# A change to a kernel

A Trainium2 kernel in raw Bass. Each change is traced through the code before it is run; then its result is given, and at the end why.

## The inputs

From the reference program:

~~~python
D_MODEL = 1024
BATCH = 1
SEQ = 512
DEPTH = 2
HEAD_DIM = 64
N_A_LAYERS = DEPTH // 2
N_B_LAYERS = DEPTH - N_A_LAYERS
MEM_LEN = 256
MEM_HEADS = 4
MEM_W = MEM_HEADS * HEAD_DIM
CONV_W = D_MODEL - MEM_W
CONV_K = 31
NSA_HEADS = (D_MODEL - MEM_W) // HEAD_DIM
NSA_W = NSA_HEADS * HEAD_DIM
NSA_KV_GROUPS = 2
HEADS_PER_GROUP = NSA_HEADS // NSA_KV_GROUPS
CMP_L = 32
CMP_STRIDE = 16
CMP_HID = 256
SEL_L = 64
N_SEL = 16
WIN = 512
Q_BLOCK = 128
D_FF = 4 * D_MODEL
KV_W = 6 * NSA_KV_GROUPS * HEAD_DIM
A_IN_W = 2 * CONV_W + MEM_W
B_IN_W = NSA_W + MEM_W + 3 * NSA_HEADS
DEPTH_2 = 1
RWKV_HEADS = 8
RWKV_WIDTH = RWKV_HEADS * HEAD_DIM
ATT_Q_HEADS = 8
ATT_KV_HEADS = 2
ATT_GROUP = ATT_Q_HEADS // ATT_KV_HEADS
ATT_WIDTH = ATT_Q_HEADS * HEAD_DIM
KV_WIDTH = ATT_KV_HEADS * HEAD_DIM
WINDOW = 128
BLOCK = 128
DECAY_LORA = 32
ICLR_LORA = 32
GATE_LORA = 96
D_FF_2 = 2816
N_BRANCH = 2
RMS_EPS = 1e-6
GN_EPS = 64e-5
ATT_COLS = ATT_WIDTH + 2 * KV_WIDTH
DEPTH_3 = 1
CHUNK = 64
def setup_inputs(seed=0):
    out = dict(first_inputs(seed))
    for name, value in second_inputs(seed + 1).items():
        if name != "x":
            out[name + "_2"] = value
    for name, value in third_inputs(seed + 2).items():
        if name != "x":
            out[name + "_3"] = value
    return out
def setup_inputs(seed=0):
    import zlib
    import numpy as np
    out = dict(_drawn_inputs(seed))
    spreads = {}
    factors = {'b_gate_b': 8.0, 'cmp_pe_k': 3.62, 'b_ada_3': 4.495, 'ssm_d_3': 5.839, 'b_glu_3': 6.192}
    for name, (base, spread) in spreads.items():
        noise = np.random.default_rng([zlib.crc32(name.encode()), seed]).standard_normal(out[name].shape)
        drawn = base * np.exp(spread * noise) if base else spread * noise
        out[name] = __import__('jax').numpy.asarray(drawn.astype(out[name].dtype))
    for name, factor in factors.items():
        out[name] = (out[name] * factor).astype(out[name].dtype)
    return out
~~~

## The kernel

This version passes the check below. Parts that the changes do not touch are left out, as marked.

~~~python
from contextlib import ExitStack
from typing import Callable, NamedTuple
import numpy as np
import concourse.bass as bass
from concourse import mybir
F = mybir.dt.float32
R = mybir.dt.float32r
I32 = mybir.dt.int32
ALU = mybir.AluOpType
ACT = mybir.ActivationFunctionType
AX = mybir.AxisListType
MUL, ADD, SUB, MAX, MIN = ALU.mult, ALU.add, ALU.subtract, ALU.max, ALU.min
# ... lines 13 to 15 left out
        self.sem, self.by, self.n, self.of = sem, by, 0, {}
        self.named = set()
    def up(self, *name):
        self.n += self.by
        if name:
            self.mark(*name)
        return self.sem, self.by
    def mark(self, *name):
        assert name not in self.named, name
        self.named.add(name)
        self.of[name] = self.n
    def at(self, *name):
        return self.sem, (self.of.get(name, 0) if Clock.draft else self.of[name])
# ... lines 29 to 32 left out
class Ring:
    def __init__(self, tiles, former=None, at=0):
        self.former, self.at = former, at
        self.tiles, self.keys, self.n, self.given, self.slot = tiles, [], 0, {}, {}
    def take(self, *key):
        i, m = self.n, len(self.tiles)
        self.n += 1
        if Clock.draft:
            self.keys.append(key)
            self.slot[key] = self.tiles[i % m]
        assert self.keys[i] == key
        free = (None, 0) if i < m else self.given.get(self.keys[i - m], (None, 0))
        if i < m and self.former:
            free = self.former.last_of(self.at + i)
        assert Clock.draft or i < m or free[1], self.keys[i - m]
        return self.slot[key], free
# ... lines 49 to 53 left out
    def of(self, *key):
        return self.slot.get(key, self.tiles[0]) if Clock.draft else self.slot[key]
    def give(self, clock, *key):
        up = clock.up(*key)
        self.given[key] = clock.now()
        return up
    def also(self, clock, *key):
        self.given[key] = clock.now()
# ... lines 62 to 64 left out
    def then_inc(self, sem, by):
        return self
# ... lines 67 to 70 left out
    def wait_ge(self, sem, v):
        if v > self.met.get(id(sem), 0):
            self.met[id(sem)] = v
            if self.eng is not None:
                self.eng.wait_ge(sem, v)
# ... lines 76 to 88 left out
    def f(self, out, src, func, bias=None, scale=1.0, accum=None):
        if self.eng is None:
            return IDLE
        kw = {} if accum is None else {"accum_out": accum}
        if bias is not None:
            kw["bias"] = bias
        return self.eng.activation(out, src, func, scale=scale, **kw)
class Vec(Seq):
    def tt(self, out, a, b, op):
        return IDLE if self.eng is None else self.eng.tensor_tensor(out, a, b, op)
# ... lines 99 to 104 left out
    def stt(self, out, a, s, b, op0, op1):
        return IDLE if self.eng is None else self.eng.scalar_tensor_tensor(out, a, s, b, op0, op1)
# ... lines 107 to 137 left out
class Net:
# ... lines 139 to 143 left out
        self.P, self.C, self.D, self.G = Clock(sem("pe")), Clock(sem("act")), Clock(sem("dve")), Clock(sem("pool"))
        banks = [ctx.enter_context(nc.psum_tensor(f"bank{i}", [128, 512], F)) for i in range(8)]
        self.ps, self.po = Ring(banks[0:6]), Ring(banks[6:8])
# ... lines 147 to 157 left out
        self.rb = sb("rb", [128, 512])
# ... lines 159 to 164 left out
        self.sq = Ring([sb(f"sq{i}", [128, 512]) for i in range(2)])
        self.mods, self.mc, self.macc = sb("mods", [128, 48]), sb("mc", [128, 8]), sb("macc", [128, 512])
        self.act_base = -(-nc.sbuf_base // 32) * 32
        self.ah, self.al = sb("ah", [128, 8, 512], R), sb("al", [128, 8, 512], R)
# ... lines 169 to 187 left out
    def tiles_at(self, base, end, shapes, rounded=()):
# ... lines 189 to 210 left out
    def load(self, kind, src, kt, nw, after, gain=None):
# ... lines 212 to 216 left out
    def slab(self, W, r0, kt, c0, nw, after=None, gain=None):
# ... lines 218 to 221 left out
        hi, lo = (t[j % self.NSPL][:, 0:kt * nw].rearrange("p (k n) -> p k n", k=kt) for t in (self.whi, self.wlo))
# ... lines 223 to 232 left out
    def sync(self, s):
        for i, (kind, src, kt, nw, after, gain) in enumerate(self.loads):
# ... lines 235 to 240 left out
            dst = self.raw[slot][:, 0:kt * nw].rearrange("p (k n) -> p k n", k=kt)
# ... lines 242 to 250 left out
        for i, (kind, src, kt, nw, after, gain) in enumerate(self.loads):
# ... lines 252 to 275 left out
    def lin(self, e, name, W, r0, kt, cols, act, ready=None, staggered=True, after=None,
            between=None, gain=None, start=0, behind=None, ahead=None, held=None, unread=0):
        P = self.P
        per = 2048 // (kt * 128) if kt in (1, 2, 4, 8) else 2
        n = start
        while n < len(cols):
# ... lines 282 to 287 left out
            for turn in ([list(range(m))] if staggered and n == 0 else [[i] for i in range(m)]):
# ... lines 289 to 296 left out
                for k in range(kt):
                    ah, al = act(k)
# ... lines 299 to 313 left out
    def lin_opening(self, e, parts, act, high, low, order=range(8), unread=0):
        P, rows, slabs = self.P, [], []
# ... lines 316 to 323 left out
        for k in order:
            ah, al = act(k)
# ... lines 326 to 337 left out
    def lin_tok(self, e, name, W, r0, kt, c0, nw, act, nt, ready=None, between=None, gain=None, after=None,
                amid=None):
        P = self.P
# ... lines 341 to 346 left out
        for k0 in range(0, kt, step):
# ... lines 348 to 353 left out
            for k, t in order:
                ah, al = act(k0 + k, t)
                if ready:
                    e.wait_ge(*ready(k0 + k))
                end = k0 + k == kt - 1
# ... lines 359 to 371 left out
        bank, free = self.ps.take(name, "sum")
# ... lines 373 to 378 left out
        bank, free = self.ps.take(name, "sum")
# ... lines 380 to 392 left out
    def warm(self, a, func):
        a.wait_ge(*self.C.now())
        a.f(self.sm[:, 63:64], self.ones[:, 0:1], func).then_inc(*self.C.up())
    def root_act(self, a, name, n, d, eps, after, ring=None):
# ... lines 397 to 420 left out
    def running_sum_pe(self, e, name, after, ring=None):
        bank, free = (ring or self.ps).take(name, "sum")
# ... lines 423 to 425 left out
    def roots_pe(self, e, name, after, by_token, ring=None):
# ... lines 427 to 461 left out
    def tiles_act(self, a, name, nxt):
        for n in range(8):
            if nxt and not nxt.late:
                self.part_act(a, nxt.name, n, nxt.gain, self.D.at(name, "x", n), nxt.used)
            elif nxt and n == 7:
                for k in range(7):
                    self.part_act(a, nxt.name, k, nxt.gain, self.D.at(name, "x", k), nxt.used)
            self.tile_squares_act(a, name, n)
        if nxt and nxt.late:
            self.part_act(a, nxt.name, 7, nxt.gain, self.D.at(name, "x", 7), nxt.used)
    def tiles_dve(self, d, name, n, nxt):
        if 0 < n < 7:
            self.tile_squares_dve(d, name, n - 1)
            if nxt and not nxt.late:
                self.part_dve(d, nxt.name, n - 1, nxt.gain)
        if n == 7:
            if nxt:
                for k in range(8) if nxt.late else (6, 7):
                    self.part_dve(d, nxt.name, k, nxt.gain)
            for k in (6, 7):
                self.tile_squares_dve(d, name, k)
    def scaled_dve(self, d, name, x, gain, kt, n, hi, lo, free, bias=None, amid=None):
        D = self.D
        def low(k):
            d.wait_ge(*self.C.at(name, "hi", k))
            d.wait_ge(*free)
            s = self.scr.of(name, k)[:, 0:n]
            if bias is None:
                d.tt(lo(k), s, hi(k).bitcast(F), SUB).then_inc(*self.scr.give(D, name, k))
            else:
                d.stt(lo(k), s, bias(k), hi(k).bitcast(F), ADD, SUB).then_inc(*self.scr.give(D, name, k))
# ... lines 493 to 504 left out
    def high_act(self, a, name, kt, n, hi, free, bias=None, amid=None):
# ... lines 506 to 515 left out
    def headnorm_roots_act(self, a, name, src, nt, ready, ss, sq, scale=1.0 / 64, eps=None):
        C = self.C
# ... lines 518 to 535 left out
        D = self.D
# ... lines 537 to 563 left out
    def stream(self, e, bank, n, cols=None):
# ... lines 565 to 568 left out
        bank, free = self.nsa_b.take(name, "cs", qi)
# ... lines 570 to 577 left out
        bank, free = self.nsa_t.take(name, "cs turned", qi)
# ... lines 579 to 592 left out
        D, nm = self.D, self.cmp_s[:, 0, :]
        bank = self.nsa_b.of(name, "cs", qi)[:, 0:384].rearrange("p (h n) -> p h n", h=12)
        d.wait_ge(*self.P.at(name, "cs", qi))
        d.red(nm, bank, MAX, negate=True).then_inc(*D.up())
# ... lines 597 to 600 left out
        D = self.D
# ... lines 602 to 616 left out
    def attention_pe(self, e, name, units, T, ready, streams={}, blocks=0, lag=0, rings=None):
        P, (sr, tr) = self.P, rings or (self.ps, self.ps)
        for s in range(len(units) // 2 + 3 + lag):
# ... lines 620 to 665 left out
            for j in range(len(pair[0][1]["v"]) if pair else 0):
                for i, u in pair:
# ... lines 668 to 670 left out
                    end = j == len(u["v"]) - 1
# ... lines 672 to 676 left out
        for free in (*sr.last(4), *tr.last(2)) if rings else ():
            e.wait_ge(*free)
    def attention_act(self, a, name, units, T, out, blocks=0, lag=0, rings=None):
        C, (sr, tr) = self.C, rings or (self.ps, self.ps)
# ... lines 681 to 711 left out
        D, (sr, tr) = self.D, rings or (self.ps, self.ps)
# ... lines 713 to 840 left out
    def mem_units(self, l, qm, h0, pair0):
        units = []
        for h, qt in self.head_pairs(4):
            hs = slice(64 * (h % 2), 64 * (h % 2) + 64)
            units.append(dict(
                q=qm[hs, h // 2, 128 * qt:128 * qt + 128], k=self.mk[l][hs, h // 2, :], nk=256, masks=[],
                scale=None, v=[(self.mv[l][:, j, 64 * h:64 * h + 64], 128) for j in range(2)],
# ... lines 848 to 853 left out
        P, C, D = self.P, self.C, self.D
# ... lines 855 to 869 left out
        bank, free = self.ps.take("cv", j)
# ... lines 871 to 899 left out
        D, last = self.D, [None, None]
# ... lines 901 to 934 left out
        bank, free = self.po.take("xin", "opening")
# ... lines 936 to 941 left out
        P, C, D = self.P, self.C, self.D
# ... lines 943 to 994 left out
    def conformer_act(self, a):
        P, C, D = self.P, self.C, self.D
# ... lines 997 to 1006 left out
        for k in range(8):
            a.wait_ge(*self.x_in[k].at("x"))
            a.f(self.ah[:, k, :], self.x[:, k, :], ACT.Copy, scale=self.p("norm_mix_g0", k)).then_inc(
                *C.up("n0", "hi", k))
        acc = self.po.of("xin", "squares")
        a.f(acc[:, :], self.x[:, 0, :], ACT.Square).then_inc(*C.up("xin", "xsq", 0))
        for k in range(1, 8):
            sq, free = self.sq.take("xin", "xsq", k)
            a.wait_ge(*free)
            a.f(sq[:, :], self.x[:, k, :], ACT.Square).then_inc(*C.up("xin", "xsq", k))
# ... lines 1017 to 1047 left out
        for t in range(4):
            a.wait_ge(*P.at("aq", t))
            a.wait_ge(*D.at("n0", "rt"))
            a.f(self.aq[:, t, :], self.ps.of("aq", t)[:, 0:256], ACT.Copy, scale=self.rt[:, t:t + 1]).then_inc(*self.ps.give(C, "aq", t))
# ... lines 1052 to 1071 left out
        def out(a, pr, bank):
            a.f(self.ah[:, 6 + pr, :], bank[:, :], ACT.Copy).then_inc(*C.up("mem0", "o", pr))
        a.wait_ge(*P.at("used", "mem"))
# ... lines 1075 to 1081 left out
        for j in range(6):
# ... lines 1083 to 1085 left out
            a.f(s[:, :], self.cv[:, j, :], ACT.Silu, scale=self.p("a_ln_g", j), bias=self.p("a_ln_b", j)).then_inc(
                *C.up())
            a.wait_ge(*C.now())
            a.f(self.ah[:, j, :], s[:, :], ACT.Copy).then_inc(*C.up("silu", j))
# ... lines 1090 to 1092 left out
    def mean_act(self, a, name, kt, after):
        a.wait_ge(*self.P.at(name, "sum"))
        a.wait_ge(*after)
        a.f(self.rb[:, :], self.ps.of(name, "sum")[:, :], ACT.Copy, scale=-1.0 / (128 * kt)).then_inc(
            *self.ps.give(self.C, name, "sum"))
    def conformer_dve(self, d):
        P, C, D = self.P, self.C, self.D
# ... lines 1100 to 1107 left out
        for k in range(1, 8):
            d.wait_ge(*C.at("xin", "xsq", k))
            d.wait_ge(*D.now())
            d.tt(self.rb[:, :] if k == 7 else acc[:, :], acc[:, :], self.sq.of("xin", "xsq", k)[:, :], ADD).then_inc(
# ... lines 1112 to 1116 left out
        def rooted(name, key, n, j):
# ... lines 1118 to 1120 left out
            d.tt(s[:, :], self.ps.of(name, n)[:, :], self.rb[:, :], MUL).then_inc(*self.ps.give(D, name, n))
# ... lines 1122 to 1169 left out
        def out(d, pr):
            d.wait_ge(*C.at("mem0", "o", pr))
            d.tt(self.al[:, 6 + pr, :], self.po.of("mem0", "o", pr)[:, :], self.ah[:, 6 + pr, :].bitcast(F),
                 SUB).then_inc(*self.po.give(D, "mem0", "o", pr))
        d.wait_ge(*P.at("used", "mem"))
# ... lines 1175 to 1182 left out
        for k in range(6):
            d.wait_ge(*C.at("cvvar", "sq", k))
            d.tt(self.cv[:, k, :], self.cv[:, k, :], self.rb[:, :], MUL).then_inc(*D.up("cvvar", "normed", k))
        D.mark("out0", "rb free")
        for j in range(6):
            d.wait_ge(*C.at("silu", j))
            d.tt(self.al[:, j, :], self.sq.of("silu", j)[:, :], self.ah[:, j, :].bitcast(F), SUB).then_inc(
# ... lines 1190 to 1192 left out
    def centre_dve(self, d, name, dst, src, tiles):
        for k in tiles:
            d.wait_ge(*self.P.at(name, "sum"))
            d.wait_ge(*self.C.at(name, "sum"))
            d.tt(dst[:, k, :], src[:, k, :], self.rb[:, :], ADD).then_inc(*self.D.up(name, "centred", k))
    def residual_dve(self, d, name, scale, nxt=None, squares=True):
        for n in range(8):
            d.wait_ge(*self.P.at(name, n))
            d.stt(self.x[:, n, :], self.ps.of(name, n)[:, :], scale(n), self.x[:, n, :], MUL, ADD).then_inc(
                *self.ps.give(self.D, name, n))
            self.D.mark(name, "x", n)
            if squares:
                self.tiles_dve(d, name, n, nxt)
# ... lines 1206 to 1216 left out
        bank, free = self.ps.take("ada", n)
# ... lines 1218 to 1223 left out
        D = self.D
# ... lines 1225 to 1247 left out
    def mlp_pe(self, e, name, gate, up, down, nt, T, ada, between=None, opening=None, last=None):
        normed = lambda k: self.D.at(f"n{name}", k)
        groups = self.mlp_groups(nt)
        def first(g):
            for p0 in range(0, len(groups[g]), 2):
                if opening and g == p0 == 0:
                    opening([((name, kind, 0, 0), 0, W[0], [W[1], W[1] + 128])
                             for kind, W in (("gate", gate), ("value", up))])
                    continue
                for kind, W in (("gate", gate), ("value", up)):
                    if W is not None:
                        later = (lambda: [normed(3 if opening else 7)]) if g or (gate and p0) else None
                        cols = [W[1] + 128 * c for c in groups[g][p0:p0 + 2]]
# ... lines 1261 to 1263 left out
        def second(g):
            u, end = g % 2, last and g == len(groups) - 1
            self.lin(e, (name, "down", g), down, 512 * g, len(groups[g]), [128 * n for n in range(8)],
                     lambda k: (T["hh"][:, u, k, :], T["hl"][:, u, k, :]),
                     lambda k: self.D.at(name, "h", g, k), False,
                     behind=(lambda n: self.sums_behind_pe(e, last, n)) if end else None)
        for g in range(len(groups) + 1):
            if g < len(groups):
                first(g)
                if g == len(groups) - 1:
                    self.P.mark("used", name)
                if ada:
                    self.ada_pe(e)
            if g:
                second(g - 1)
                if ada and g < len(groups):
                    self.ada_pe(e)
    def relu_act(self, a, name, T, g, p0):
        for i in range(p0, p0 + 2):
            gt = T["gt"][i][:, :]
            a.wait_ge(*self.D.at(name, "relu", g, i))
            if g > 1:
                a.wait_ge(*self.P.at((name, "down", g - 2), 7))
            a.f(T["hh"][:, g % 2, i, :], gt, ACT.Square).then_inc(*self.C.up())
            a.wait_ge(*self.C.now())
            a.f(gt, gt, ACT.Square).then_inc(*self.C.up(name, "hh", g, i))
    def relu_dve(self, d, name, T, g, p0):
        for i in range(p0, p0 + 2):
# ... lines 1292 to 1295 left out
            d.stt(T["gt"][i][:, :], self.ps.of(*key)[:, :], 0.0, self.rb[:, :], MAX, MUL).then_inc(
                *self.ps.give(self.D, *key))
            self.D.mark(name, "relu", g, i)
        for i in range(p0, p0 + 2):
            d.wait_ge(*self.C.at(name, "hh", g, i))
            d.tt(T["hl"][:, g % 2, i, :], T["gt"][i][:, :], T["hh"][:, g % 2, i, :].bitcast(F), SUB).then_inc(
                *self.D.up(name, "h", g, i))
    def gated_act(self, a, name, T, g, pair, p0, rooted):
        P, C, D = self.P, self.C, self.D
# ... lines 1305 to 1315 left out
        for i in pair:
            if g > 1:
                a.wait_ge(*P.at((name, "down", g - 2), 7))
# ... lines 1319 to 1321 left out
    def gated_dve(self, d, name, T, g, pair, p0, rooted):
        P, C, D = self.P, self.C, self.D
        if rooted:
            for i in pair:
# ... lines 1326 to 1329 left out
                d.tt(T["gt"][i][:, :], self.ps.of(*key)[:, :], self.rb[:, :], MUL).then_inc(*self.ps.give(D, *key))
                D.mark(name, "rooted", g, i)
        for i in pair:
# ... lines 1333 to 1338 left out
            if rooted:
                d.wait_ge(*D.now())
                d.tt(s[:, :], s[:, :], self.rb[:, :], MUL).then_inc(*D.up())
            D.mark(name, "made", g, i)
        for i in pair:
            d.wait_ge(*C.at(name, "hh", g, i))
            d.tt(T["hl"][:, g % 2, i, :], self.scr.of(name, "h", g, i)[:, :], T["hh"][:, g % 2, i, :].bitcast(F),
                 SUB).then_inc(*self.scr.give(D, name, "h", g, i))
    def mlp_act(self, a, name, gated, nt, T, rooted, squares, nxt, extra=None):
        groups = self.mlp_groups(nt)
        for g in range(len(groups)):
            if extra:
                extra(g)
            for p0 in range(0, len(groups[g]), 2):
                if gated:
                    self.gated_act(a, name, T, g, range(p0, min(p0 + 2, len(groups[g]))), p0, rooted)
# ... lines 1355 to 1361 stand in the diff
        for g in range(len(groups) + 1):
            if g < len(groups):
                for p0 in range(0, len(groups[g]), 2):
                    if gated:
                        self.gated_dve(d, name, T, g, range(p0, min(p0 + 2, len(groups[g]))), p0, rooted)
                    else:
                        self.relu_dve(d, name, T, g, p0)
                    if turns:
                        turns(g)
                if ada:
                    self.ada_dve(d)
            if g:
                end = g == len(groups)
                if end:
                    D.mark(name, "rb free")
                for n in range(8):
# ... lines 1378 to 1389 stand in the diff
                    self.ada_dve(d)
    def relu_mlp_pe(self, e, l, prev):
        name = f"mlp{l}"
        self.mlp_pe(e, name, None, (self.A["w_mlp_in"][l], 0), self.A["w_mlp_out"][l], 32, self.mlp1_t[l], True,
                    self.roots_once(e, f"n{name}", prev, False))
        self.barrier(e, self.P, name)
    def relu_mlp_act(self, a, l, nxt, last=None):
        name = f"mlp{l}"
        self.roots_act(a, f"n{name}", False)
        self.mlp_act(a, name, False, 32, self.mlp1_t[l], True, True, nxt)
        if last:
            last()
        self.barrier(a, self.C, name)
# ... lines 1403 to 1409 stand in the diff
        return self.kvt[:, t, 256:768].rearrange("p (a n) -> p a n", a=2)[:, :, 0:128]
    def halves_pe(self, e, bank, o, src):
        for u in range(2):
            t = e.mm(bank[64 * u:64 * u + 64, o:o + 128], src, self.ident, True, True)
        return t
    def blocks_in_pe(self, e, name, c0):
        for g in range(2):
# ... lines 1417 to 1423 left out
        P, T, banks = self.P, self.cmp_t, []
# ... lines 1425 to 1440 left out
        P, C, T = self.P, self.C, self.cmp_t
        bank, free = self.ps.take(name, "cmp")
# ... lines 1443 to 1455 left out
        P, D = self.P, self.D
        bank, free = self.ps.take("cmpk", "keys")
# ... lines 1458 to 1473 left out
        C, kb = self.C, self.cmp_t["kb"]
# ... lines 1475 to 1484 left out
    def compressed_key_act(self, a):
        P, C, D = self.P, self.C, self.D
        a.wait_ge(*P.at("cmpk", "cmp"))
        a.f(self.cmp_t["sq"][0:31, :], self.ps.of("cmpk", "cmp")[0:31, 0:128], ACT.Square).then_inc(*C.up("cmpk", "sq"))
        ss = self.sm[0:31, 0:2]
        a.wait_ge(*D.at("cmpk", "ss"))
        a.f(ss, ss, ACT.Sqrt, scale=1.0 / 64, bias=self.c("eps6")[0:31, :]).then_inc(*C.up("cmpk", "root"))
    def keys_act(self, a):
        P, C = self.P, self.C
# ... lines 1494 to 1496 left out
        for u in range(2):
            half = slice(64 * u, 64 * u + 64)
            t = a.f(self.kcT[half, :, 32 * u:32 * u + 31], src[half, :, :], ACT.Copy, scale=self.p("k_norm_g0")[half, :])
            t.then_inc(*(self.ps.give(C, "cmpk", "keys") if u else C.up()))
        for i, dst in enumerate((self.ksT, self.kwT)):
            for g in range(2):
                a.wait_ge(*P.at("kk", "turned", i, g))
                a.f(dst[:, g, :], self.ps.of("kk", "turned", i, g)[:, :], ACT.Copy,
                    scale=self.p(f"k_norm_g{i + 1}")).then_inc(*self.ps.give(C, "kk", "turned", i, g))
# ... lines 1506 to 1514 left out
        C, D, T = self.C, self.D, self.cmp_t
        bank, ss = self.ps.of("cmpk", "cmp"), self.sm[0:31, 0:2]
# ... lines 1517 to 1525 left out
    def nsa_units(self):
        units = []
        for pr in range(6):
            for qi in range(4):
# ... lines 1530 to 1533 left out
                for part, (kT, vc) in enumerate(((self.ksT, 384), (self.kwT, 640))):
                    for h in heads:
                        units.append(dict(
                            q=query(h), k=kT[half(h), g, 0:nk], nk=nk, masks=[(self.causalR, 128 * qi, 128)],
                            guard=True, scale=self.gts[:, qi, 3 * h + part + 1:3 * h + part + 2],
# ... lines 1539 to 1553 left out
    def nsa_pe(self, e):
        P, C, D, A = self.P, self.C, self.D, self.A
        W = A["b_w_in"][0]
        normed = lambda k: D.at("nkv", k)
        def kv(c0):
            self.lin_tok(e, f"kv{c0}", A["w_kv"], 0, 8, c0, 256, self.xact_t, 4, normed,
                         gain=lambda k: self.p("kv_norm_g", k, 4),
# ... lines 1561 to 1584 left out
        bank, free = self.ps.take("bgate", "turned")
# ... lines 1586 to 1603 left out
    def nsa_act(self, a):
        P, C, D, A, T = self.P, self.C, self.D, self.A, self.cmp_t
# ... lines 1606 to 1608 left out
        def columns(name, dst):
            for t in range(4):
                a.wait_ge(*P.at(name, t))
                a.f(dst(t), self.ps.of(name, t)[:, 0:256], ACT.Copy, scale=self.rt[:, t:t + 1]).then_inc(
# ... lines 1613 to 1626 left out
        for t in range(4):
# ... lines 1628 to 1630 left out
            a.f(self.sq.tiles[t % 2][:, 0:256].rearrange("p (a n) -> p a n", a=2), self.key_heads(t),
                ACT.Square).then_inc(*C.up("kk", "sq", t))
# ... lines 1633 to 1635 left out
        a.f(self.kss[:, :], self.kss[:, :], ACT.Sqrt, scale=1.0 / 64, bias=self.c("eps6")).then_inc(*C.up("kk", "root"))
# ... lines 1637 to 1648 left out
        for w in range(2):
            t = a.f(self.vcm[:, :, 64 * w:64 * w + 64], src, ACT.Copy, scale=self.c(f"rows{w}"))
            t.then_inc(*(self.ps.give(C, "cmpv", "cmp") if w else C.up()))
        self.headnorm_turned_act(a, "q0", 4, 8, lambda pr: self.p("b_q_norm_g"), lambda pr: self.bqT[:, pr, :])
        self.warm(a, ACT.Sigmoid)
        a.wait_ge(*D.at("bgate", "rooted"))
        a.f(self.gf[:, :], self.gf[:, :], ACT.Sigmoid, bias=self.p("b_gate_b")).then_inc(*C.up("bgate", "sigmoid"))
        self.warm(a, ACT.Exp)
# ... lines 1657 to 1661 left out
        def out(a, pr, bank):
            a.f(self.ah[:, pr, :], bank[:, :], ACT.Copy).then_inc(*C.up("nsa", "o", pr))
        self.attention_act(a, "nsa", self.nsa_units(), self.nsa_at, out, 4, 2, (self.nsa_s, self.nsa_t))
        self.tiles_act(a, "out1", self.after_nsa)
        self.barrier(a, C, "nsa")
    def nsa_dve(self, d):
        P, C, D = self.P, self.C, self.D
# ... lines 1669 to 1692 left out
        d.tt(self.gf[:, :], self.ps.of("bgate", 0)[:, :], self.rb[:, :], MUL).then_inc(
# ... lines 1694 to 1702 left out
        def out(d, pr):
            d.wait_ge(*C.at("nsa", "o", pr))
            d.tt(self.al[:, pr, :], self.po.of("nsa", "o", pr)[:, :], self.ah[:, pr, :].bitcast(F), SUB).then_inc(
                *self.po.give(D, "nsa", "o", pr))
        self.attention_dve(d, "nsa", self.nsa_units(), self.nsa_at, out, None, 4, 2, (self.nsa_s, self.nsa_t))
        D.mark("out1", "rb free")
# ... lines 1709 to 1711 left out
    def layout2(self):
        end = 229344
        R = self.stage_base
        mix = self.tiles_at(R, end, dict(
# ... lines 1716 to 1719 left out
        self.swa_t = self.tiles_at(past, end, dict(qT=[4, 512], ns=[8]))
# ... lines 1721 to 1724 left out
        at = self.act_tiles(dict(**{f"p{i}": [512] for i in range(self.NP)},
                                 **{f"pt{i}": [512] for i in range(self.NT)}, st=[self.NSM, 4, 2]))
        self.swa_at = dict(p=[at[f"p{i}"] for i in range(self.NP)], pt=[at[f"pt{i}"] for i in range(self.NT)],
                           st=at["st"])
        rest = self.tiles_at(past - 4 * 3072, end, dict(AR1=[16, 128], Pp=[16, 65], gw=[4, 512], ST=[2, 4, 64]))
# ... lines 1730 to 1741 left out
        self.wkv_t = dict(**rest, **blocks, **wide, Xs=four(self.rb[:, 0:256]), SP=four(self.rb[:, 256:512]),
                          pc=self.sm[:, 0:32], mu=self.sm[:, 32:48], ka=self.sm[:, 48:52], rn=self.wkv_rn)
        low = self.tiles_at(self.act_base + 16384, self.act_base + 32768, dict(gr0=[4, 512], gr1=[4, 512]))
        self.mrg2 = self.merge_tiles(R + 4 * 4096, end, 1, [low["gr0"], low["gr1"]])
        self.gates2 = self.nc.dram_tensor("gates_2", (16, 128, 512), F).ap()
    def merge_tiles(self, past, end, first, both=None):
        names = [f"{n}{br}" for br in (first, 1 - first) for n in ("yh", "yl")]
        t = self.tiles_at(past, end, dict(**{n: [4, 512] for n in names}, **({} if both and both[0] is not None else dict(gr=[4, 512]))), names)
# ... lines 1750 to 1757 left out
    def ffn2_act(self, a, name, nxt):
        if name == "ffn2":
            a.dma(self.m3["sp"][:, :], self.A["ssm"]).then_inc(*self.small_in["ssm"].up("ssm"))
        self.roots_act(a, f"n{name}", False)
        self.mlp_act(a, name, True, 22, self.mlp1_t[0], True, name == "ffn1", nxt,
                     (lambda g: {2: self.ssm_sines_act, 3: self.ssm_cosines_act}.get(g, lambda a: None)(a))
                     if name == "ffn2" else None)
        if name == "ffn2":
            self.norm_squares_act(a, self.fin, self.table_zeros_act)
# ... lines 1767 to 1773 stand in the diff
            def turns(g):
                if g < 2:
                    self.some(first, 15)
                elif g > 2:
                    self.some(second, 8)
                elif ("ssm", "quarter") not in self.D.named:
                    run(first)
                    self.ssm_quarter_dve(d)
        self.mlp_dve(d, name, True, 22, self.mlp1_t[0], add, True, name == "ffn1", name == "ffn1", nxt,
# ... lines 1783 to 1791 left out
    def swa_units(self):
        units, kT, at = [], self.swa_k, self.m2["at"]
        for h, qi in self.head_pairs(8):
# ... lines 1795 to 1798 left out
            units.append(dict(
                q=self.swa_t["qT"][s, h // 2, 128 * qi:128 * qi + 128], k=kT[s, g, 128 * j0:128 * (qi + 1)],
                nk=nk, masks=masks, scale=None, sink=self.swa_t["ns"][:, h:h + 1],
# ... lines 1802 to 1804 left out
    def mixer2_pe(self, e):
        P, C, D, A, m = self.P, self.C, self.D, self.A, self.m2
# ... lines 1807 to 1825 left out
        P.mark("used", "mix2")
# ... lines 1827 to 1843 left out
        P.mark("used", "out2")
        self.barrier(e, P, "mix2")
    def mixer2_act(self, a):
        P, C, D, A, m = self.P, self.C, self.D, self.A, self.m2
        self.roots_act(a, "nmix2", True)
        for c0, n in ((0, 512), (512, 256)):
            for t in range(4):
                a.wait_ge(*P.at(f"at{c0}", t))
                a.f(m["at"][:, t, c0:c0 + n], self.ps.of(f"at{c0}", t)[:, 0:n], ACT.Copy,
                    scale=self.rt[:, t:t + 1]).then_inc(*self.ps.give(C, f"at{c0}", t))
        def heads(n):
# ... lines 1855 to 1868 left out
            for g in range(2 if n == 10 else 0):
                a.wait_ge(*P.at("swk", "turned", g))
                a.f(self.swa_k[:, g, :], self.ps.of("swk", "turned", g)[:, :], ACT.Copy,
                    scale=self.p("attn_k_norm")).then_inc(*self.ps.give(C, "swk", "turned", g))
# ... lines 1873 to 1888 left out
        self.tiles_act(a, "out2", self.after_mix2)
# ... lines 1890 to 1904 left out
    def mixer2_dve(self, d):
        P, C, D, m = self.P, self.C, self.D, self.m2
# ... lines 1907 to 1910 left out
        for n in range(14):
# ... lines 1912 to 1915 left out
            d.tt(q[:, 1:513], self.ps.of("shift", n)[:, :], self.rb[:, :], MUL).then_inc(*self.ps.give(D, "shift", n))
            d.wait_ge(*free)
            d.wait_ge(*D.now())
            d.tt(s[:, :], q[:, 0:512], q[:, 1:513], SUB).then_inc(*D.up())
            d.wait_ge(*D.now())
            dst = [m["r"][:, n % 4, :], m["k"][:, n % 4, :], m["v"][:, n % 4, 64:576], m["sA"][:, n % 4 % 2, :]][n // 4]
            d.stt(dst, s[:, :], self.p("mu", n), q[:, 1:513], MUL, ADD).then_inc(*self.scr.give(D, "shift step", n))
# ... lines 1923 to 1925 left out
        for n in range(16):
# ... lines 1927 to 1933 left out
            d.tt(s[:, :], self.ps.of("gates2", n)[:, :], self.rb[:, :], MUL).then_inc(*self.ps.give(D, "gates2", n))
# ... lines 1935 to 1959 left out
        at, rwc = self.load("const", self.A["rwc"].rearrange("p (k n) -> p k n", k=1), 1, NRWC, None)
# ... lines 1961 to 1970 left out
    def key_squares_act(self, a, q):
        if q:
            a.wait_ge(*self.P.at("wkv", 0, "ss"))
        for j in range(4):
            a.f(self.key_square(j, slice(0, 256)), self.m2["k"][:, j, self.tok(q)], ACT.Square,
                scale=self.p("rwkv_k_k", j)).then_inc(*self.C.up())
        self.C.mark("wkv", q, "squares")
    def key_sums_pe(self, e, q):
        b, free = self.ps.take("wkv", q, "ss")
        e.wait_ge(*free)
        e.wait_ge(*self.C.at("wkv", q, "squares"))
# ... lines 1982 to 1987 left out
    def key_roots_act(self, a):
        for q in range(2):
            a.wait_ge(*self.P.at("wkv", q, "ss"))
            a.f(self.wkv_rn[:, 16 * q:16 * q + 16], self.ps.of("wkv", q, "ss")[:, 0:16], ACT.Sqrt).then_inc(
# ... lines 1992 to 2001 left out
    def low_of_branch_dve(self, d, name, T, br, src, tiles=range(4)):
        for k in tiles:
            d.wait_ge(*self.C.at(name, "hi part", br, k))
            d.tt(T["lo"][br][:, k, :], src[:, k, :], T["hi"][br][:, k, :].bitcast(F), SUB).then_inc(
# ... lines 2006 to 2011 left out
    def merge_pe(self, e, name, T, Ws, after, between=None):
# ... lines 2013 to 2018 left out
    def merge_act(self, a, name, T, gates, saved):
# ... lines 2020 to 2030 left out
        for i, (half, br, n) in enumerate(order):
# ... lines 2032 to 2035 left out
            if br != T["first"]:
                m = 4 * half + n
                a.wait_ge(*self.D.at(name, "value", m))
                a.f(self.ah[:, m, :], self.scr.of(name, m)[:, :], ACT.Copy).then_inc(*self.C.up(name, "hi", m))
    def merge_dve(self, d, name, T):
        D, i = self.D, 0
        for half, br in self.merge_order(T):
            if i == 4:
                yield
            for n in range(4):
# ... lines 2046 to 2053 left out
                dst = s[:, :] if second else T["gr"][half][:, n, :]
                d.tt(dst, self.ps.of(*key)[:, :], g[:, :], MUL).then_inc(*self.ps.give(D, *key))
                self.sq.also(D, name, half, br, n)
                if second:
# ... lines 2058 to 2060 left out
                    d.tt(self.al[:, m, :], s[:, :], self.ah[:, m, :].bitcast(F), SUB).then_inc(
# ... lines 2062 to 2085 left out
    def layout3(self):
        end, R = 229344, self.stage_base
# ... lines 2088 to 2115 left out
    def mod(self, i, k):
        return self.mods[:, 8 * i + k:8 * i + k + 1]
    def layout_norms(self):
        at = lambda o, n, m: self.macc[:, o:o + n * m].rearrange("p (a b) -> p a b", b=m)
# ... lines 2120 to 2133 left out
    def norm_sums_pe(self, e, T, k):
        P, name, n = self.P, T["name"], T["n"]
# ... lines 2136 to 2138 left out
        bank = self.po.of(name, "sums")
# ... lines 2140 to 2144 left out
        e.wait_ge(*self.C.at(name, "xsq", k))
# ... lines 2146 to 2148 left out
        i.then_inc(*self.sq.give(P, name, "xsq", k))
    def norm_squares_act(self, a, T, behind=None):
        self.warm(a, ACT.Sqrt)
        for k in range(8):
# ... lines 2153 to 2155 left out
            a.f(s[:, :], self.x[:, k, :], ACT.Square).then_inc(*self.C.up(T["name"], "xsq", k))
# ... lines 2157 to 2160 left out
        bank, free = self.ps.take(name, "token sums")
# ... lines 2162 to 2166 left out
        bank, free = ring.take(T["name"], "factor", i)
# ... lines 2168 to 2186 left out
    def sums_dve(self, d, T):
        P, D, name, n = self.P, self.D, T["name"], T["n"]
        d.wait_ge(*P.at(name, "xsq", 7))
# ... lines 2190 to 2192 left out
        bank = self.ps.of(name, "token sums")[:, 0:128].rearrange("p (c i) -> p c i", i=32)[:, :, 0:n]
# ... lines 2194 to 2214 left out
        D, w, g, D1 = self.D, self.fin["w"], self.p("final_norm", 0, 8), 1.0 / 1024
# ... lines 2216 to 2224 left out
        D, C, T = self.D, self.C, self.fin
# ... lines 2226 to 2256 left out
    def final_dve(self, d):
        D, T, name = self.D, self.fin, "nmix3"
        self.final_stats_dve(d)
        for k in range(9):
            if k < 8:
                s, free = self.scr.take(name, k)
                R = self.factor_dve(d, T, 0)
# ... lines 2264 to 2280 left out
        D, w, D1 = self.D, self.ln1["w"], 1.0 / 1024
# ... lines 2282 to 2299 left out
        bank, free = self.ps.take("nffn3", "means")
# ... lines 2301 to 2306 left out
        bank = self.ps.of("nffn3", "means")
# ... lines 2308 to 2311 left out
        D, C, T = self.D, self.C, self.ln1
# ... lines 2313 to 2355 left out
    def ln1_dve(self, d):
        D, T, name = self.D, self.ln1, "nffn3"
# ... lines 2358 to 2367 left out
        for k in range(8):
# ... lines 2369 to 2379 left out
            R = self.factor_dve(d, T, 3)
# ... lines 2381 to 2386 left out
        D, w = self.D, self.ln2_w
# ... lines 2388 to 2397 left out
        D, C, T = self.D, self.C, self.ln2
# ... lines 2399 to 2417 left out
        P, C, D, A, m = self.P, self.C, self.D, self.A, self.m3
# ... lines 2419 to 2432 left out
        bank, free = self.st_a.take("st", "unread", 1)
# ... lines 2434 to 2449 left out
    def mixer3_act(self, a):
        P, C, D, A, m = self.P, self.C, self.D, self.A, self.m3
# ... lines 2452 to 2462 left out
        for i, n in enumerate(self.FEATS):
# ... lines 2464 to 2467 left out
            dst = m["qk"][:, n, :] if n < 8 else m["u"][:, n - 8, :]
# ... lines 2469 to 2496 left out
        P, C, D, m = self.P, self.C, self.D, self.m3
# ... lines 2498 to 2539 left out
        P, C, D, T, m = self.P, self.C, self.D, self.st_t, self.m3
# ... lines 2541 to 2577 left out
    def stick_act(self, a):
        P, C, D, T, m = self.P, self.C, self.D, self.st_t, self.m3
# ... lines 2580 to 2590 left out
        def scores(g, units, j, n):
# ... lines 2592 to 2596 left out
            for i, h in units:
                ab = T["ab"][i % 4][:, 0:n]
                a.wait_ge(*C.at("st", "abs", i))
                a.f(ab, ab, ACT.Exp, scale=-1.0).then_inc(*C.up("st", "exp", i))
# ... lines 2601 to 2617 left out
    def stick_dve(self, d):
# ... lines 2619 to 2624 left out
        def after(g, units, j, n):
            for i, h in units:
                w = T["lw"][i % 8][:, 0:n]
                d.wait_ge(*P.at("st", "a", i))
                d.tt(w, w, self.st_a.of("st", "a", i)[:, 0:n], SUB).then_inc(*self.st_a.give(D, "st", "a", i))
                D.mark("st", "log", i)
        def sums(g, units, j, n):
            for i, h in units:
# ... lines 2633 to 2640 left out
                d.stt(w[:, 0:n], bank[:, 0:n], 0.0, s[:, 0:n], MIN, SUB).then_inc(*self.st_s.give(D, "st", "s", i))
# ... lines 2642 to 2694 left out
    def cmul_turns(self, d, o, a, b, tmp):
        d.tt(o[0], a[0], b[0], MUL).then_inc(*self.D.up())
        yield from self.step(d, d.tt(tmp, a[1], b[1], MUL))
        d.tt(o[0], o[0], tmp, SUB).then_inc(*self.D.up())
# ... lines 2699 to 2776 left out
    def turns_of_angles(self, d, T, rho, tmp, t16, m8, er, ei, e2r, e2i):
# ... lines 2778 to 2782 left out
        cur, nxt = (er, ei), (e2r, e2i)
        for l in range(6):
# ... lines 2785 to 2788 left out
            if l < 5:
                yield from self.cmul_turns(d, nxt, cur, cur, t16)
                cur, nxt = nxt, cur
# ... lines 2792 to 2877 left out
    def load_u(self, e, j):
        e.wait_ge(*self.C.at("feat", 11))
        if j:
            e.wait_ge(*self.P.at("end", "mix3 in"))
# ... lines 2882 to 2891 left out
    def ssm_pe(self, e, s):
# ... lines 2893 to 2921 left out
        for q2 in range(2):
            j = self.ssm_piece(s, 3 + q2)
            if j is None:
                continue
# ... lines 2926 to 2956 left out
    def ssm_dve(self, d, s):
# ... lines 2958 to 2965 left out
        w = self.rb[:, 0:256]
# ... lines 2967 to 2971 left out
        if j is not None:
# ... lines 2973 to 2985 left out
            d.tt(gi, gi, w, SUB).then_inc(*D.up())
# ... lines 2987 to 3002 left out
                    opening=lambda parts: self.opening_pe(e, self.ln1, parts), last=self.ln2)
        self.factors_pe(e, self.ln2)
    def ffn3_act(self, a):
        self.ln1_act(a)
        self.mlp_act(a, "ffn3", True, 22, self.mlp1_t[0], False, False, None)
        self.norm_squares_act(a, self.ln2)
        self.ln2_act(a)
# ... lines 3010 to 3016 stand in the diff
        self.conformer_pe(e)
        self.relu_mlp_pe(e, 0, "out0")
        self.nsa_pe(e)
        self.relu_mlp_pe(e, 1, "out1")
        self.ffn2_pe(e, "ffn1", "mlp1")
        self.mixer2_pe(e)
        self.ffn2_pe(e, "ffn2", "out2")
# ... lines 3024 to 3273 left out
class WkvAct:
# ... lines 3275 to 3280 left out
    def vectors(self, q):
# ... lines 3282 to 3286 left out
        for name, dst, bias in (("w", T["c"], "rwkv_w0"), ("a", T["a"], "rwkv_a0")):
            for j in range(4):
                b = self.bank(q, name, j // 2)[:, 256 * (j % 2):256 * (j % 2) + 256]
                a.f(dst[:, j, :], b, ACT.Sigmoid, bias=net.p(bias, j)).then_inc(
# ... lines 3291 to 3294 left out
        a.f(T["Pp"][:, :, 1:65], Pi, ACT.Exp, scale=-0.6065306597126334).then_inc(*C.up())
        a.wait_ge(*C.now())
        a.f(Pi, Pi, ACT.Exp, scale=0.6065306597126334).then_inc(*C.up("wkv", q, "Pi"))
        yield
    def bonus(self, q):
# ... lines 3300 to 3303 left out
        for j in range(4):
            b = self.bank(q, "g", j // 2)[:, 256 * (j % 2):256 * (j % 2) + 256]
            a.f(T["gw"][:, j, t], b, ACT.Copy, scale=net.p("rwkv_ln_w", j)).then_inc(*C.up("wkv", q, "gw", j))
# ... lines 3307 to 3350 left out
    def post(self, p, late=4):
# ... lines 3352 to 3360 left out
        a.f(s[:, :], net.scr.of("wkv", "ys", p)[:, :], ACT.Square).then_inc(*C.up("wkv", "y squares", p))
# ... lines 3362 to 3364 left out
        a.f(mu, mu, ACT.Sqrt, scale=1.0 / 64, bias=net.c("epsg")).then_inc(*C.up("wkv", "root", p))
# ... lines 3366 to 3750 left out
~~~

## The check

Each version is built for the chip and then run in the instruction-level simulator with its race detector on. The run must end, and the outputs must be finite and agree with the reference within bounds. A version can fail by a data race, a semaphore race, a deadlock, NaN or inf, wrong values, a read of memory that it has not written, or a refusal by the build. The simulator fills memory that was never written with NaN and refuses most reads of bytes that still belong to an earlier tile.

## Change 1, to the kernel above

~~~diff
--- before.py
+++ after.py
@@ -1355,7 +1355,48 @@
                 else:
                     self.relu_act(a, name, T, g, p0)
         if squares:
-            self.tiles_act(a, name, nxt)
+            self.sums_act_in_psum(a, name, len(groups) - 1, nxt)
+    def sums_act_in_psum(self, a, name, g, nxt):
+        C = self.C
+        for n in range(8):
+            bank = self.ps.of((name, "down", g), n)
+            a.wait_ge(*self.D.at(name, "x", n))
+            a.wait_ge(*self.P.at("used", nxt.used))
+            a.f(self.x[:, n, :], bank[:, :], ACT.Copy).then_inc(*C.up(name, "x", n))
+            a.f(self.ah[:, n, :], bank[:, :], ACT.Copy, scale=nxt.gain(n)).then_inc(*C.up(nxt.name, "hi", n))
+            if n == 0:
+                self.warm(a, ACT.Sqrt)
+                a.wait_ge(*self.D.at(name, "rb free"))
+                dst = self.rb
+            else:
+                dst, free = self.sq.take(name, "xsq", n)
+                a.wait_ge(*free)
+            a.wait_ge(*C.at(name, "x", n))
+            a.f(dst[:, :], self.x[:, n, :], ACT.Square).then_inc(*C.up(name, "xsq", n))
+    def sums_dve_in_psum(self, d, name, g, n, nxt):
+        C, D = self.C, self.D
+        def low(k):
+            bank = self.ps.of((name, "down", g), k)
+            d.wait_ge(*C.at(nxt.name, "hi", k))
+            d.stt(self.al[:, k, :], bank[:, :], nxt.gain(k), self.ah[:, k, :].bitcast(F), MUL, SUB).then_inc(
+                *self.ps.give(D, (name, "down", g), k))
+            D.mark(nxt.name, k)
+        def square(k):
+            d.wait_ge(*C.at(name, "xsq", k))
+            if k == 0:
+                return
+            if k > 1:
+                d.wait_ge(*D.at(name, "xsq", k - 1))
+            d.tt(self.rb[:, :], self.rb[:, :], self.sq.of(name, "xsq", k)[:, :], ADD).then_inc(
+                *self.sq.give(D, name, "xsq", k))
+        for k in (range(n - 1, n) if n < 7 else (6, 7)):
+            if k >= 0:
+                low(k)
+                if n < 7:
+                    square(k)
+        if n == 7:
+            square(6)
+            square(7)
     def mlp_dve(self, d, name, gated, nt, T, add, rooted, squares, ada, nxt, turns=None, amid=None):
         P, C, D = self.P, self.C, self.D
         groups = self.mlp_groups(nt)
@@ -1378,12 +1419,15 @@
                     key = ((name, "down", g - 1), n)
                     d.wait_ge(*P.at(*key))
                     d.wait_ge(*D.at(name, "sum", g - 2, n) if g > 1 else (None, 0))
-                    add(d, n, self.ps.of(*key)).then_inc(*self.ps.give(D, *key))
+                    bank = self.ps.of(*key)
+                    if end and squares:
+                        add(d, n, bank, bank[:, :]).then_inc(*D.up(name, "x", n))
+                        self.sums_dve_in_psum(d, name, g - 1, n, nxt)
+                        continue
+                    add(d, n, bank, self.x[:, n, :]).then_inc(*self.ps.give(D, *key))
                     D.mark(name, "sum", g - 1, n)
                     if end:
                         D.mark(name, "x", n)
-                        if squares:
-                            self.tiles_dve(d, name, n, nxt)
                 if end and amid:
                     amid()
                 if ada and not end:
@@ -1403,7 +1447,7 @@
     def relu_mlp_dve(self, d, l, nxt, amid=None):
         name = f"mlp{l}"
         self.roots_dve(d, f"n{name}", False)
-        add = lambda d, n, bank: d.tt(self.x[:, n, :], self.x[:, n, :], bank[:, :], ADD)
+        add = lambda d, n, bank, out: d.tt(out, self.x[:, n, :], bank[:, :], ADD)
         self.mlp_dve(d, name, False, 32, self.mlp1_t[l], add, True, True, True, nxt, amid=amid)
         self.barrier(d, self.D, name)
     def key_heads(self, t):
@@ -1767,7 +1811,7 @@
         self.barrier(a, self.C, name)
     def ffn2_dve(self, d, name, nxt):
         self.roots_dve(d, f"n{name}", False)
-        add = lambda d, n, bank: d.stt(self.x[:, n, :], bank[:, :], 0.5, self.x[:, n, :], MUL, ADD)
+        add = lambda d, n, bank, out: d.stt(out, bank[:, :], 0.5, self.x[:, n, :], MUL, ADD)
         if name == "ffn2":
             self.final_weights_dve(d)
             first, second = self.ssm_angles_dve(d), self.ssm_setup_dve(d)
@@ -3010,7 +3054,7 @@
     def ffn3_dve(self, d):
         self.ln1_dve(d)
         self.ln2_weights_dve(d)
-        add = lambda d, n, bank: d.stt(self.x[:, n, :], bank[:, :], self.mod(5, n), self.x[:, n, :], MUL, ADD)
+        add = lambda d, n, bank, out: d.stt(out, bank[:, :], self.mod(5, n), self.x[:, n, :], MUL, ADD)
         self.mlp_dve(d, "ffn3", True, 22, self.mlp1_t[0], add, False, False, False, None)
         self.ln2_dve(d)
     def tensor(self, e):
~~~

### Trace

1. The hunks in order.
- `mlp_act`: `tiles_act` gives way to `sums_act_in_psum`. ScalarE copies the last "down" bank (ring `ps`, 6 banks) into `x[:, n, :]` and, scaled, into `ah[:, n, :]`, then squares `x` into `rb` or ring `sq`; clock C.
- New `sums_dve_in_psum`: `low(k)` reads the bank and `ah`, writes `al[:, k, :]` and gives the bank on D; `square(k)` adds `sq` into `rb`.
- `mlp_dve`: when `end and squares`, `add` writes the bank in place, D is marked `(name, "x", n)`, and the give moves into `low`.
- Three `add` lambdas gain `out`; elsewhere `out` is `x[:, n, :]` as before.

2. Callers and keys. `squares` is true for mlp0, mlp1 and ffn1. With `nt` = 32 and `second(g)` reading rows `512 * g`, there are 8 groups. ScalarE uses `len(groups) - 1` = 7; VectorE has `end` at g = 8 and passes `g - 1` = 7. Both name `((name, "down", 7), n)`. Is `nxt` ever None here? The call sites of `relu_mlp_act` are left out.

3. VectorE order, writing C names under `nxt.name` as "hi".
- n = 0: add(0); `range(-1, 0)` gives k = -1, skipped.
- n = 1: add(1), low(0), square(0), which only waits.
- n = 4: add(4), low(3), square(3).
- n = 7: add(7), low(6), low(7), square(6), square(7).
Every k gets one low, so every bank is given once.

4. ScalarE order for each n: wait `D.at(name, "x", n)`, wait `P.at("used", nxt.used)`, copy to `x`, copy to `ah`, Square. Clock C rises by one at each: with base c, n = 1 holds x at c+5, hi at c+6, xsq at c+7, since n = 0 took x, hi, warm and xsq.

5. Operands. The in-place add has one PSUM input (`bank`) and one SBUF input (`x`), and writes fp32 to PSUM. The Trainium skill, "PSUM — Partial Sum Buffer", allows VectorE one tensor input from PSUM and 4-byte writes there. `low` also has one PSUM tensor input, with `nxt.gain(k)` its scalar. ScalarE reads PSUM in fp32. All are legal on that count.

6. Do two engines meet on one bank? The same page warns that any two engines on one bank and quadrant collide, reads against reads included. For bank n the chain is: last matmul, `d.wait_ge(*P.at(*key))`, add, `a.wait_ge(*self.D.at(name, "x", n))`, two ScalarE reads, `d.wait_ge(*C.at(nxt.name, "hi", k))`, the read in `low`, `ps.give`, next matmul. The "hi" increment sits on the second and last ScalarE read of the bank; the Square reads `x`, not the bank. That wait closes the VectorE side, and the give in `low` closes the TensorE side.

7. Same-engine pair add(n) then low(n) on the bank: low waits on C "hi", which came after ScalarE waited on D "x". The read-after-write is ordered through ScalarE.

8. Written-bits. VectorE overwrites a bank whose group has ended, and no matmul accumulates onto that value before the give. The next group on the bank starts as it did before the change, so nothing in the diff alters what it overwrites.

9. Deadlock over six banks? TensorE takes bank n = 6 in the slot of bank 0, free after low(0), which follows add(1). add(1) needs matmul group 1 and low(0) needs ScalarE hi(0); neither needs bank 6. Bank 7 needs low(1), after add(2). ScalarE's wait on `P.at("used", nxt.used)` is now at n = 0 even for a late `nxt`. `mlp_pe` marks `("used", name)` after `first(7)`, before `second(6)` and `second(7)`; a mark of that name is met early. The value of `nxt.used` is left out. `sq.take(name, "xsq", 3)` needs square(1), issued in trip n = 2 behind add(2) and low(1), whose own wait is only for xsq(1). `D.at(name, "rb free")` is marked before add(0). No cycle appears.

10. Writes to `x[:, n, :]`. The writer is now ScalarE. Its wait on D "x" follows the add that read `x[:, n, :]`, and that add waited on `D.at(name, "sum", g - 2, n)`. The Square waits on `C.at(name, "x", n)`, which covers the same-engine read. The mark `(name, "sum", 7, n)` is skipped, and no g = 9 asks for it.

11. Later readers of `x`. `D.at(name, "x", n)` no longer means `x` is written. For VectorE, square(7) waits on C xsq(7), which comes after the Square waited on x(7) and every earlier Square waited on its own x; so VectorE's later reads in `residual_dve` and the next add are ordered. The removed `part_act` and `tile_squares_act` waited on that D mark; their bodies are left out, as are any other users of it. `relu_mlp_act` ends in `self.barrier(a, self.C, name)`.

12. `rb`. ScalarE writes it at n = 0 after "rb free", marked at D's count after the last `relu_dve` read. square(0) waits on xsq(0) and returns without a mark; square(1) skips the D wait by `if k > 1`, and its read of `rb` is covered by C xsq(1) > xsq(0). square(2) waits on `D.at(name, "xsq", 1)`, which `sq.give(D, name, "xsq", 1)` marks through `clock.up(*key)`. square(7) marks `(name, "xsq", 7)` on D. The name that `running_sum_pe` waits on is left out.

13. `warm` writes `sm[:, 63:64]` after `a.wait_ge(*self.C.now())`, which orders it against earlier ScalarE work. Whether the removed `tile_squares_act` warmed at the same point is left out.

14. `ah` and `al`. The write to `ah[:, n, :]` follows the "used" wait. `low` has no such wait of its own, yet C "hi" comes after it, so the write to `al[:, k, :]` cannot overtake TensorE's last read. `D.mark(nxt.name, k)` supplies `normed = lambda k: self.D.at(f"n{name}", k)`; it follows both `ah` and `al` being written.

15. Values. The bank holds x + down (or x + 0.5·down for ffn1). `x` gets an fp32 copy, `ah` gets gain·x, and `al` gets gain·x − ah by `MUL, SUB`. The squares of all eight tiles sum into `rb`: tile 0 directly, tiles 1 to 7 by addition. No tile is allocated, so space is unchanged.

16. Weighing. No printed line leaves an access unordered, a wait unmet or an operand illegal. The riskiest new access is the three-engine use of the last "down" bank, closed by `d.wait_ge(*C.at(nxt.name, "hi", k))` ahead of the read in `low` and by the give attached to that read. The remaining doubt lies in unprinted lines: `nxt.used`, names that the removed helpers marked, and other users of the D "x" mark. The version is expected to pass.

Verdict before the run: it passes the check (chance of passing: 76 in 100).

### Result

The version passed the check. It also gave the right result on a Trainium2 chip.

## Why change 1 passed

A near version failed with a data race:

~~~text
PsumBankConflict: PSUM bank conflict (core 0): DVE READ(bank2) and the earlier Activation READ(bank2) both use PSUM bank 2, partitions 0-31, and nothing orders them: the earlier instruction is Activation instruction #248 and engine DVE is only synchronized with Activation instructions through #246.
Prior Instruction I-18675 : ACT Activation out=[dt.float32@sq0_20_set:[[512, 128], [1, 512]]] in=[dt.float32@bank2_set:[[512, 128], [1, 512]], 0, 1, 0] func=ActivationFunctionType.Square  update:S[act]++1
[cut]
~~~

From that version to this one:

~~~diff
--- before.py
+++ after.py
@@ -1363,6 +1363,6 @@
             a.wait_ge(*self.D.at(name, "x", n))
             a.wait_ge(*self.P.at("used", nxt.used))
+            a.f(self.x[:, n, :], bank[:, :], ACT.Copy).then_inc(*C.up(name, "x", n))
             a.f(self.ah[:, n, :], bank[:, :], ACT.Copy, scale=nxt.gain(n)).then_inc(*C.up(nxt.name, "hi", n))
-            a.f(self.x[:, n, :], bank[:, :], ACT.Copy).then_inc(*C.up())
             if n == 0:
                 self.warm(a, ACT.Sqrt)
@@ -1372,5 +1372,6 @@
                 dst, free = self.sq.take(name, "xsq", n)
                 a.wait_ge(*free)
-            a.f(dst[:, :], bank[:, :], ACT.Square).then_inc(*C.up(name, "xsq", n))
+            a.wait_ge(*C.at(name, "x", n))
+            a.f(dst[:, :], self.x[:, n, :], ACT.Square).then_inc(*C.up(name, "xsq", n))
     def sums_dve_in_psum(self, d, name, g, n, nxt):
         C, D = self.C, self.D
@@ -1378,8 +1379,6 @@
             bank = self.ps.of((name, "down", g), k)
             d.wait_ge(*C.at(nxt.name, "hi", k))
-            if k == 0:
-                d.wait_ge(*C.at(name, "xsq", 0))
-            i = d.stt(self.al[:, k, :], bank[:, :], nxt.gain(k), self.ah[:, k, :].bitcast(F), MUL, SUB)
-            i.then_inc(*(self.ps.give(D, (name, "down", g), 0) if k == 0 else D.up()))
+            d.stt(self.al[:, k, :], bank[:, :], nxt.gain(k), self.ah[:, k, :].bitcast(F), MUL, SUB).then_inc(
+                *self.ps.give(D, (name, "down", g), k))
             D.mark(nxt.name, k)
         def square(k):
@@ -1391,5 +1390,4 @@
             d.tt(self.rb[:, :], self.rb[:, :], self.sq.of(name, "xsq", k)[:, :], ADD).then_inc(
                 *self.sq.give(D, name, "xsq", k))
-            self.ps.also(D, (name, "down", g), k)
         for k in (range(n - 1, n) if n < 7 else (6, 7)):
             if k >= 0:
~~~

The weakest place is the last "down" bank, which ScalarE and VectorE now both read. The rule comes from the Trainium skill, "PSUM — Partial Sum Buffer": two engines on one bank and quadrant collide, reads against reads included. The message applies the same rule.

Here ScalarE reads the bank exactly twice, and the second read carries `C.up(nxt.name, "hi", n)`. The Square reads `self.x[:, n, :]` after `a.wait_ge(*C.at(name, "x", n))`. So `d.wait_ge(*C.at(nxt.name, "hi", k))` in `low` covers every ScalarE read of the bank, and `ps.give` sits on the last VectorE read.

The near version put "hi" on the first of three bank reads, followed by the copy to `x` and `a.f(dst[:, :], bank[:, :], ACT.Square)`. Its `low` waited on "xsq" only `if k == 0`. For k ≥ 1 hi, copy and Square are consecutive on ScalarE, which fits the message: DVE synchronized through #246, the Square I-18675 at #248, output `sq0` rather than `rb`. The DVE reader of bank2 is not named; it is likely the `stt` in `low`. No chip run of the near version is shown; the passing version's correct chip result is stated separately from the simulator pass.

The trace in hindsight. Step 6 decided it: "hi" sits on the last ScalarE read of the bank and the Square reads `x`, exactly the ordering that the near version lacked. Steps 2, 9, 11, 12 and 13 left doubts on unprinted lines: whether `nxt` can be None, the value of `nxt.used`, other users of `D.at(name, "x", n)`, the name that `running_sum_pe` waits on, and the earlier placing of `warm`. The pass settles these for the built kernel and the check's inputs: no missing mark, no deadlock and no race was reported.

To carry over. When a change lets ScalarE and VectorE both read one PSUM bank and quadrant, list every read of that bank and check that the second engine's wait covers the first engine's last read of it: through a mark attached to that read or to a later compute instruction of that engine, through the increment of a drain after it, or through a chain of waits by other engines that starts from one of these; unordered, read against read also collides.
